# A change to a kernel

A Trainium2 kernel in Tile. Each change is traced through the code before it is run; then its result is given, and at the end why.

## The inputs

From the reference program:

~~~python
D_MODEL = 1024
BATCH = 1
SEQ = 512
DEPTH = 2
GRID_W = 64
CTX_LEN = 256
N_EVEN = (DEPTH + 1) // 2
N_ODD = DEPTH // 2
MLA_HEADS = 8
QK_NOPE_DIM = 64
QK_ROPE_DIM = 32
QK_HEAD_DIM = QK_NOPE_DIM + QK_ROPE_DIM
V_HEAD_DIM = 64
Q_LORA_RANK = 384
KV_LORA_RANK = 256
QK_SCALE = QK_HEAD_DIM ** -0.5
ROPE_BASE = 10000.0
BLOCK_Q = 128
CONV_GROUPS = 8
CONV_GROUP_DIM = 64
CONV_DIM = CONV_GROUPS * CONV_GROUP_DIM
CONV_WIDTH = 3
CONV_OFFSET = Q_LORA_RANK + KV_LORA_RANK + QK_ROPE_DIM
IN_PROJ_DIM = CONV_OFFSET + 3 * CONV_DIM
MIX_OUT_DIM = MLA_HEADS * V_HEAD_DIM + CONV_DIM
FOURIER_GROUPS = 4
FOURIER_GROUP_DIM = D_MODEL // FOURIER_GROUPS
D_FF = ((8 * D_MODEL + 3 * 256 - 1) // (3 * 256)) * 256
EPS = 1e-6
kernel_name = "hybrid_mla_shortconv_fnet_dit_block"
_drawn_inputs = setup_inputs
def setup_inputs(seed: int = 0) -> dict:
    key = jax.random.key(seed)
    ks = jax.random.split(key, 24)
    nrm = jax.random.normal
    f32 = jnp.float32
    D = D_MODEL
    return {
        "x": nrm(ks[0], (BATCH, SEQ, D), f32),
        "c": nrm(ks[1], (BATCH, D), f32),
        "ctx": nrm(ks[2], (BATCH, CTX_LEN, D), f32),
        "c_ctx": nrm(ks[3], (D,), f32),
        "ada_w": nrm(ks[4], (DEPTH, D, 6 * D), f32) * D ** -0.5,
        "ada_b": nrm(ks[5], (DEPTH, 6 * D), f32) * 0.01,
        "norm1_g": 1.0 + 0.02 * nrm(ks[6], (DEPTH, D), f32),
        "norm2_g": 1.0 + 0.02 * nrm(ks[7], (DEPTH, D), f32),
        "w_in": nrm(ks[8], (N_EVEN, D, IN_PROJ_DIM), f32) * D ** -0.5,
        "q_norm_g": 1.0 + 0.02 * nrm(ks[9], (N_EVEN, Q_LORA_RANK), f32),
        "kv_norm_g": 1.0 + 0.02 * nrm(ks[10], (N_EVEN, KV_LORA_RANK), f32),
        "w_uq": nrm(ks[11], (N_EVEN, Q_LORA_RANK, MLA_HEADS * QK_HEAD_DIM), f32) * Q_LORA_RANK ** -0.5,
        "w_ukv": nrm(ks[12], (N_EVEN, KV_LORA_RANK, MLA_HEADS * (QK_NOPE_DIM + V_HEAD_DIM)), f32) * KV_LORA_RANK ** -0.5,
        "q_gain": 1.0 + 0.02 * nrm(ks[13], (N_EVEN, QK_HEAD_DIM), f32),
        "k_gain": 1.0 + 0.02 * nrm(ks[14], (N_EVEN, QK_HEAD_DIM), f32),
        "conv_w": nrm(ks[15], (N_EVEN, CONV_WIDTH, CONV_DIM), f32) * CONV_WIDTH ** -0.5,
        "w_o": nrm(ks[16], (N_EVEN, MIX_OUT_DIM, D), f32) * MIX_OUT_DIM ** -0.5,
        "w_fourier": nrm(ks[17], (N_ODD, D, D), f32) * D ** -0.5,
        "ffn_w1": nrm(ks[18], (DEPTH, D, D_FF), f32) * D ** -0.5,
        "ffn_w3": nrm(ks[19], (DEPTH, D, D_FF), f32) * D ** -0.5,
        "ffn_w2": nrm(ks[20], (DEPTH, D_FF, D), f32) * D_FF ** -0.5,
    }
def setup_inputs(seed=0):
    import zlib
    import numpy as np
    out = dict(_drawn_inputs(seed))
    spreads = {}
    factors = {'ctx': 5.537,
     'norm2_g': 3.807,
     'q_norm_g': 8.0,
     'kv_norm_g': 8.0,
     'q_gain': 8.0,
     'k_gain': 8.0}
    for name, (base, spread) in spreads.items():
        noise = np.random.default_rng([zlib.crc32(name.encode()), seed]).standard_normal(out[name].shape)
        drawn = base * np.exp(spread * noise) if base else spread * noise
        out[name] = __import__('jax').numpy.asarray(drawn.astype(out[name].dtype))
    for name, factor in factors.items():
        out[name] = (out[name] * factor).astype(out[name].dtype)
    return out
~~~

## The kernel

This version passes the check below. Parts that the changes do not touch are left out, as marked.

~~~python
from contextlib import ExitStack
import numpy as np
import concourse.bass as bass
import concourse.tile as tile
from concourse import bass_utils, mybir
from concourse._compat import with_exitstack
F32 = mybir.dt.float32
F32R = mybir.dt.float32r
BF16 = mybir.dt.bfloat16
I32 = mybir.dt.int32
AF = mybir.ActivationFunctionType
ALU = mybir.AluOpType
AX = mybir.AxisListType
P = 128
D = 1024
KT = 8
T = 512
L = 256
H = 8
NOPE = 64
ROPE = 32
HD = 96
QL = 384
KVL = 256
DFF = 2816
FT = DFF // P
HFT = FT // 2
EPS = 1e-6
QK_SCALE = HD ** -0.5
C_N1, C_N2, C_AB, C_QN, C_KVN, C_CW, C_QK, C_MASK = 0, 16, 32, 128, 131, 133, 145, 147
NCOL = 148
RAW = 6
RING = 5
NPE = 1
WARM = 4
WARM2 = 10
WARM3 = 3
WARM4 = 8
CTX_DOTS = 2
ORDER = (1, 2, 3, 4, 0, 5, 6, 7)
A0 = 1
WO_DOTS = 3
FUP = 11
FUP2 = 4
WF_AHEAD = 5
class Ordered:
    def __init__(self, tc, eng):
        self.tc, self.eng, self.on = tc, eng, False
    def __getattr__(self, name):
        fn = getattr(self.eng, name)
        def call(*args, **kw):
            ins = fn(*args, **kw)
            return self.tc.keep_in_program_order(ins) if self.on else ins
        return call
class Core:
    def __init__(self, tc):
        self.tensor, self.vector, self.scalar = (Ordered(tc, e) for e in (tc.nc.tensor, tc.nc.vector, tc.nc.scalar))
        self.gpsimd, self.sync = tc.nc.gpsimd, tc.nc.sync
    def ordered(self, on, *names):
        for nm in names:
            getattr(self, nm).on = on
@with_exitstack
def backbone(ctx: ExitStack, tc: tile.TileContext, a, out):
    nc = Core(tc)
    PSUM = bass.MemoryType.PSUM
    def pool(name, bufs=1, side="left"):
        return tc.alloc_tile_pool(name=name, bufs=bufs, side=side, reuse_waits="tile")
    const = ctx.enter_context(tc.tile_pool(name="const", bufs=1))
    rawp = ctx.enter_context(tc.tile_pool(name="rawp", bufs=RAW))
    ps = {}
    def psum(name):
        if ps:
            ps["pool"].release()
        ps["pool"] = tc.alloc_tile_pool(name=name, bufs=1, space=PSUM, reuse_waits="tile")
    def ps2(name):
        return ps["pool"].tile([P, 2, 512], F32, tag="s2", name=name, bufs=3)
    def ps1(name):
        return ps["pool"].tile([P, 512], F32, tag="b", name=name, bufs=2)
    psum("ps_a")
    def load(src, name):
        t = rawp.tile([P, src.shape[1]], F32, tag="raw", name=name)
        nc.sync.dma_start(out=t, in_=src)
        return t
    def f(ap):
        return ap.bitcast(F32)
    def split(hi, lo, src):
        nc.scalar.copy(hi, src)
        nc.vector.tensor_sub(lo, src, f(hi))
    def mm3(o, l, r, start, stop):
        nc.tensor.matmul(o, l[0], r[0], start=start, stop=False)
        nc.tensor.matmul(o, l[0], r[1], start=False, stop=False)
        nc.tensor.matmul(o, l[1], r[0], start=False, stop=stop)
    def wsplit(wpool, src, name, r_=None):
        if r_ is None:
            r_ = load(src, name)
        n = r_.shape[1]
        hi = wpool.tile([P, n], F32R, tag="whi", name=name + "h")
        lo = wpool.tile([P, n], F32R, tag="wlo", name=name + "l")
        split(hi, lo, r_)
        return hi, lo
    def step(it, n=1):
        for _ in range(n):
            next(it, None)
    ccs = const.tile([P, KT, 2], F32, name="ccs")
    nc.sync.dma_start(out=ccs, in_=a["cc"])
    ident = const.tile([P, P], F32, name="ident")
    nc.sync.dma_start(out=ident, in_=a["ident"])
    cols = const.tile([P, NCOL], F32, name="cols")
    ones = const.tile([P, P], F32, name="ones")
    nc.vector.memset(ones, 1.0)
    nc.scalar.activation(ccs, ccs, AF.Silu)
    pe_id = const.tile([64, ROPE], F32, name="pe_id")
    def col(base, n=1):
        return cols[:, base:base + n]
    x = const.tile([P, KT, T], F32, name="x")
    csil = const.tile([P, D], F32, name="csil")
    junk = const.tile([P, D], BF16, name="junk")
    mod = const.tile([P, 2, 48], F32, name="mod")
    cmod = const.tile([P, 16], F32, name="cmod")
    amod = const.tile([P, 2, 2, KT], F32, name="amod")
    camod = const.tile([P, KT], F32, name="camod")
    def silu_rows(which):
        o = ps2(f"cb{which}")
        for i in range(KT):
            one = ccs[:, i, which:which + 1]
            nc.tensor.matmul(o[:, i // 4, (i % 4) * P:(i % 4 + 1) * P], one.broadcast_to([P, P]), ident, start=True, stop=True)
        return o
    def dot(dst, w, vec):
        tc.keep_in_program_order(
            nc.vector.scalar_tensor_tensor(junk, w, 1.0, vec, op0=ALU.mult, op1=ALU.mult, accum_out=dst))
    def dot_pool(dst, w, vec):
        for s in (slice(0, 512), slice(512, 1024)):
            tc.keep_in_program_order(nc.gpsimd.tensor_mul(w[:, s], w[:, s], vec[:, s]))
            yield
        tc.keep_in_program_order(nc.gpsimd.tensor_add(w[:, 0:512], w[:, 0:512], w[:, 512:1024]))
        yield
        tc.keep_in_program_order(nc.scalar.activation(junk[:, 0:512], w[:, 0:512], AF.Identity, accum_out=dst))
    def scale_cols(dst, sc, gain):
        nc.vector.scalar_tensor_tensor(dst, sc, 1.0, gain, op0=ALU.add, op1=ALU.mult)
    def ada_chunk(l, chunk, by_pool=False):
        m = chunk * 8
        for i in range(8):
            w = load(a["ada"][l, m + i], f"ada{l}_{m + i}")
            if by_pool:
                yield from dot_pool(mod[:, l, m + i:m + i + 1], w, csil)
            else:
                dot(mod[:, l, m + i:m + i + 1], w, csil)
                yield
        nc.vector.tensor_add(mod[:, l, m:m + 8], mod[:, l, m:m + 8], col(C_AB + 48 * l + m, 8))
        if chunk in (1, 4):
            which = 0 if chunk == 1 else 1
            scale_cols(amod[:, l, which, :], mod[:, l, m:m + 8], col((C_N1, C_N2)[which] + 8 * l, 8))
    def small(name, n):
        t = const.tile([P, 32], F32, tag="small", name=name, bufs=6)
        return t[:, :n]
    def rsqrt(dst, v, n, name):
        s = const.tile([P, 64], F32, tag="rs_s", name=name + "s", bufs=2)
        t = const.tile([P, 64], F32, tag="rs_t", name=name + "t", bufs=2)
        s, t = s[:, :n], t[:, :n]
        nc.scalar.activation(s, v, AF.Sqrt)
        nc.vector.reciprocal(s, s)
        nc.vector.scalar_tensor_tensor(t, s, -0.5, s, op0=ALU.mult, op1=ALU.mult)
        nc.vector.tensor_mul(t, t, v)
        nc.vector.scalar_tensor_tensor(dst, t, 1.5, s, op0=ALU.add, op1=ALU.mult)
    def rsqrt_dve(dst, v, n, name):
        y = const.tile([P, 64], F32, tag="rs_s", name=name + "s", bufs=2)[:, :n]
        t = const.tile([P, 64], F32, tag="rs_t", name=name + "t", bufs=2)[:, :n]
        nc.vector.tensor_scalar(y.bitcast(I32), v.bitcast(I32), 1, None, op0=ALU.arith_shift_right)
        nc.vector.tensor_scalar(y.bitcast(I32), y.bitcast(I32), -1.0, float(0x5F3759DF), op0=ALU.mult, op1=ALU.add)
        for j in range(3):
            nc.vector.scalar_tensor_tensor(t, y, -0.5, y, op0=ALU.mult, op1=ALU.mult)
            nc.vector.tensor_mul(t, t, v)
            nc.vector.scalar_tensor_tensor(dst if j == 2 else y, t, 1.5, y, op0=ALU.add, op1=ALU.mult)
    class Sums:
        def __init__(self, wp, n, name, bufs=2, chains=1):
            self.wp, self.name, self.seen, self.i, self.bufs = wp, name, set(), 0, bufs
            self.accs = [wp.tile([P, n], F32, tag="nacc", name=f"{name}acc{i}", bufs=2) for i in range(chains)]
        def add(self, src, t0, t1, last=False):
            chain = self.i % len(self.accs)
            self.i += 1
            a_ = self.accs[chain][:, t0:t1]
            if (chain, t0) in self.seen:
                sq = self.wp.tile([P, t1 - t0], F32, tag="nsq", name=f"{self.name}sq{self.i}", bufs=self.bufs)
                nc.scalar.activation(sq, src, AF.Square)
                if last:
                    self.accs.append(sq)
                else:
                    nc.vector.tensor_add(a_, a_, sq)
            else:
                nc.scalar.activation(a_, src, AF.Square)
                self.seen |= {(chain, t0), (chain, (t0 + t1) // 2)}
        def mean(self, t0, t1, width, dst):
            nt = (t1 - t0) // P
            st = ps1(f"{self.name}st{t0}")
            for t in range(nt):
                s = slice(t0 + t * P, t0 + (t + 1) * P)
                for acc in self.accs:
                    nc.tensor.matmul(st[:, t:t + 1], acc[:, s], ones[:, 0:1], start=acc is self.accs[0], stop=acc is self.accs[-1])
            nc.vector.tensor_scalar(dst, st[:, :nt], 1.0 / width, EPS, op0=ALU.mult, op1=ALU.add)
        def rstd(self, t0, t1, fill=lambda: None, rr=None):
            nt = (t1 - t0) // P
# ... lines 202 to 205 left out
            if rr is None:
                rr = self.wp.tile([P, nt, P], F32, tag="nt", name=f"{self.name}rr{t0}", bufs=2)
# ... lines 208 to 210 left out
            for t in range(nt):
                nc.tensor.transpose(rb[:, t * P:(t + 1) * P], rr[:, t, :], ident)
            return rb[:, 0:t1 - t0]
    def norm_apply(wp, src, rb, A, sh, hi, lo, t0, t1, name):
        def low(k, t):
            nc.vector.scalar_tensor_tensor(lo[:, k, t0:t1], t, sh[:, k:k + 1], f(hi[:, k, t0:t1]), op0=ALU.add, op1=ALU.subtract)
        late = []
        for k in range(KT):
            t = wp.tile([P, t1 - t0], F32, tag="nt", name=f"{name}t{k}", bufs=2)
            nc.vector.scalar_tensor_tensor(t, src[:, k, t0:t1], A[:, k:k + 1], rb, op0=ALU.mult, op1=ALU.mult)
            nc.scalar.activation(hi[:, k, t0:t1], t, AF.Identity, bias=sh[:, k:k + 1])
            if late:
                low(*late.pop())
            late.append((k, t))
        low(*late.pop())
    mixp = pool("mixp")
    mix = mixp.tile([P, KT, T], F32, name="mix")
# ... lines 228 to 230 left out
    h_hi = p1.tile([P, KT, T], F32R, name="h_hi")
    h_lo = p1.tile([P, KT, T], F32R, name="h_lo")
    early = pool("early", side="right")
    xn = early.tile([P, KT, T], F32, name="xn")
    def warm(n):
        o = ps1("warm")
        for i in range(n):
            nc.tensor.matmul(o[:, 0:P], ones, ones, start=True, stop=True)
    nc.ordered(True, "vector", "scalar", "tensor")
    for kk in range(4):
        nc.sync.dma_start(out=x[:, 2 * kk:2 * kk + 2, :], in_=a["xT"][:, 2 * kk:2 * kk + 2, :])
    ccsil = p1.tile([P, D], F32, name="ccsil")
    warm(WARM)
# ... lines 244 to 251 left out
    def pair_cols(m_, k):
        return m_[:, 0:16].rearrange("p (two k) -> p two k", two=2)[:, :, k]
    def mod_load(k):
        if k < NPE:
            rows[k] = [load(a["adap"][k, hh], f"adap{k}_{hh}") for hh in range(2)]
        else:
            rows[k] = [load(a["ada"][0, base + k], f"ada0_{base + k}") for base in (0, 8)]
        rows[k].append(load(a["wqkv"][k], f"wqkv{k}"))
    mod_ps = {}
    def mod_pe(k):
        o = ps1(f"mp{k}")
        for j in range(2):
            for i in range(8):
                nc.tensor.matmul(o[:, 2 * j:2 * j + 2], rows[k][j][:, i * P:(i + 1) * P], ccs[:, i, :], start=(i == 0), stop=(i == 7))
                yield
        mod_ps[k] = o[:, 0:4].rearrange("p (s v) -> p s v", v=2)
    def mod_dot(k, i):
        m = k + 8 * i
        dot(mod0[:, m:m + 1], rows[k][i], csil)
    def mod_finish(k):
        b_ = pair_cols(cols[:, C_AB:C_AB + 16], k)
        if k < NPE:
            nc.vector.tensor_add(pair_cols(cmod, k), mod_ps[k][:, :, 1], b_)
            mk = mod_ps[k][:, :, 0]
        else:
            mk = pair_cols(mod0, k)
        nc.vector.scalar_tensor_tensor(amod0[:, k:k + 1], mk[:, 1:2], bias1[:, k:k + 1], col(C_N1 + k), op0=ALU.add, op1=ALU.mult)
        nc.vector.tensor_add(mod0[:, k:k + 1], mk[:, 0:1], b_[:, 0:1])
    qw = {}
    def qkv_split(k):
        r_ = rows[k][2]
        wh = wr.tile([P, 704], F32R, tag="whi", name=f"wqkvh{k}")
        wl = wr.tile([P, 640], F32R, tag="wlo", name=f"wqkvl{k}")
        nc.scalar.copy(wh[:, 0:672], r_)
        nc.vector.tensor_sub(wl, r_[:, 0:640], f(wh[:, 0:640]))
        nc.vector.tensor_sub(wh[:, 672:704], r_[:, 640:672], f(wh[:, 640:672]))
        qw[k] = wh, wl
    def hi_lo_affine(hk, lk, src, scale, bias, n, name):
        t = p1.tile([P, n], F32, tag="nt", name=name, bufs=2)
        nc.scalar.activation(t, src, AF.Identity, scale=scale, bias=bias)
        nc.scalar.activation(hk, src, AF.Identity, scale=scale, bias=bias)
        return lambda: nc.vector.tensor_sub(lk, t, f(hk))
    order = ORDER
    sums = Sums(early, T, "nx", 4, 2)
    mod_load(order[0])
    nc.sync.dma_start(out=cols, in_=a["cols"])
    nc.sync.dma_start(out=pe_id, in_=a["pe_id"])
    for k in range(KT):
        sums.add(x[:, k, :], 0, T)
# ... lines 301 to 304 left out
    bias1 = p1.tile([P, KT], F32, name="bias1")
# ... lines 306 to 308 left out
    def xnk(k):
        nc.vector.tensor_mul(xn[:, k, :], x[:, k, :], rb)
    mod_dot(order[0], 1)
    nc.vector.tensor_scalar_add(bias1, col(C_AB + 8, KT), 1.0)
    xnk(order[0])
    mod_finish(order[0])
# ... lines 315 to 319 left out
    for n, k in enumerate(order):
# ... lines 321 to 347 left out
        for i in range(2):
            nc.tensor.matmul(ppe, wh[:, 640:704], r[i], start=(n == 0 and i == 0), stop=(n == 7 and i == 1))
    nc.ordered(False, "vector", "scalar", "tensor")
    cq_hi = pk.tile([P, 3, T], F32R, name="cq_hi")
    cq_lo = pk.tile([P, 3, T], F32R, name="cq_lo")
    cl_hi = pk.tile([P, 2, T], F32R, name="cl_hi")
    cl_lo = pk.tile([P, 2, T], F32R, name="cl_lo")
    cc_hi = pk.tile([P, 2, L], F32R, name="cc_hi")
    cc_lo = pk.tile([P, 2, L], F32R, name="cc_lo")
    pe_f = pk.tile([64, T + L], F32, name="pe_f")
    eps_q = pk.tile([P, 4], F32, name="eps_q")
    mkv = pk.tile([P, 6], F32, name="mkv")
    rkv = pk.tile([P, 6], F32, name="rkv")
    def gain_split(src, g, hi, lo):
        nc.scalar.activation(hi, src, AF.Identity, scale=g)
        nc.vector.scalar_tensor_tensor(lo, src, g, f(hi), op0=ALU.mult, op1=ALU.subtract)
    srcs = [(f"wc{ct}_{w}", a["wconv"][ct, w]) for ct in range(3) for w in range(3)]
    srcs += [(f"wkvc{c}", a["wkvc"][c]) for c in range(3)]
# ... lines 366 to 368 left out
    def fetch(n=1):
        for _ in range(n):
            if len(stream) < len(srcs):
                nm, src = srcs[len(stream)]
                stream.append(wsplit(wr, src, nm))
    def weight():
        taken.append(stream[len(taken)])
        return taken[-1]
    fetch(2)
    sq_q, sq_kv = Sums(p1, T, "sq"), None
    for i in range(3):
        gain_split(pq[i], col(C_QN + i), cq_hi[:, i, :], cq_lo[:, i, :])
        sq_q.add(pq[i], 0, T)
    sq_q.mean(0, T, QL, eps_q)
    nc.vector.tensor_scalar_mul(eps_q, eps_q, EPS)
    sq_kv = Sums(p1, T, "skv")
    for i in range(2):
        gain_split(pkv[i], col(C_KVN + i), cl_hi[:, i, :], cl_lo[:, i, :])
        sq_kv.add(pkv[i], 0, T)
    sq_kv.mean(0, T, KVL, mkv[:, 0:4])
# ... lines 389 to 392 left out
    def conv(ct, side_work):
        def one(which, o):
            w = weight()
            for k in range(KT):
                s = slice(k * P, (k + 1) * P)
                mm3(o, (w[0][:, s], w[1][:, s]), (h_hi[:, k, :], h_lo[:, k, :]), k == 0, k == 7)
            fetch()
            side_work()
# ... lines 401 to 404 left out
        cs = p1.tile([P, T], F32, tag="nsq", name=f"cs{ct}", bufs=2)
        nc.scalar.copy(cs, ocu[:, 0, :])
        one(2, ocu[:, 1, :])
        z = cv.tile([P, T + 2], F32, tag="z", name=f"z{ct}", bufs=1)
# ... lines 409 to 411 left out
        y = p1.tile([P, T], F32, tag="nt", name=f"y{ct}", bufs=2)
        w0 = C_CW + 3 * ct
        nc.scalar.activation(y, z[:, 0:T], AF.Identity, scale=col(w0))
        nc.vector.scalar_tensor_tensor(y, z[:, 1:T + 1], col(w0 + 1), y, op0=ALU.mult, op1=ALU.add)
        nc.vector.scalar_tensor_tensor(y, z[:, 2:T + 2], col(w0 + 2), y, op0=ALU.mult, op1=ALU.add)
        nc.vector.tensor_mul(mix[:, ct, :], ob, y)
    ctxT = ctxp.tile([P, KT, L], F32, name="ctxT")
    hc_hi = ctxp.tile([P, KT, L], F32R, name="hc_hi")
    hc_lo = ctxp.tile([P, KT, L], F32R, name="hc_lo")
    nc.sync.dma_start(out=ctxT, in_=a["ctxT"])
    s_ = Sums(p1, L, "nc")
    for k in range(KT):
        s_.add(ctxT[:, k, :], 0, L)
    def ctx_work():
        for k in range(NPE, KT):
            for base in (0, 8):
                w = load(a["ada"][0, base + k], f"adac{base + k}")
                dot(cmod[:, base + k:base + k + 1], w, ccsil)
                yield
            nc.vector.tensor_add(pair_cols(cmod, k), pair_cols(cmod, k), pair_cols(cols[:, C_AB:C_AB + 16], k))
        scale_cols(camod, cmod[:, 8:16], col(C_N1, 8))
        rc = s_.rstd(0, L)
        yield
        norm_apply(p1, ctxT, rc, camod, cmod, hc_hi, hc_lo, 0, L, "nc")
        yield
# ... lines 437 to 452 left out
    for m in range(2):
        gain_split(ckv[m], col(C_KVN + m), cc_hi[:, m, :], cc_lo[:, m, :])
        sc_.add(ckv[m], 0, L)
    nc.gpsimd.memset(pe_f[32:64, T:T + L], 0.0)
# ... lines 457 to 465 left out
    vv_last = last.tile([P, 6, P], F32R, name="vv_last")
    tok = pool("tok", side="right")
    q_tok = tok.tile([P, H, 4, HD], F32, name="q_tok")
    k_tok = tok.tile([P, H, 6, HD], F32, name="k_tok")
    hp = pool("heads", side="right")
    lived = pool("lived", side="right")
    vv = lived.tile([P, 6, H, P], F32R, name="vv")
    qsc = lived.tile([P, 4, H], F32, name="qsc")
    rope_t = lived.tile([P, 2, 4, ROPE], F32, name="rope_t")
    nc.sync.dma_start(out=rope_t, in_=a["rope"])
    grep = lived.tile([P, 4, ROPE], F32, name="grep")
    nc.sync.dma_start(out=grep, in_=a["grep"])
    gtab = lived.tile([P, 4, 4, ROPE], F32, name="gtab")
    for i in range(4):
        g_b = grep[:, i:i + 1, :].broadcast_to([P, 4, ROPE])
        nc.gpsimd.tensor_mul(gtab[:, i, :, :], rope_t[:, i % 2, :, :], g_b)
    def swap(ap):
        v = ap.rearrange("p n (b h e) -> p n b h e", b=2, h=2)
        return v[:, :, :, 0, :], v[:, :, :, 1, :]
    ssq = lived.tile([P, 4, H], F32, name="ssq")
    rq = lived.tile([P, 4, H], F32, name="rq")
    def uq_tile(t, uq, eng):
# ... lines 488 to 494 left out
        sq = pk.tile([P, 768], F32, tag="qsq", name=f"qsq{t}", bufs=2)
# ... lines 496 to 498 left out
        nc.vector.reduce_sum(ssq[:, t, :], sq.rearrange("p (h d) -> p h d", h=H), axis=AX.X)
        nc.vector.tensor_scalar(ssq[:, t, :], ssq[:, t, :], 1.0 / HD, eps_q[:, t:t + 1], op0=ALU.mult, op1=ALU.add)
        qr = q_tok[:, :, t, NOPE:HD]
        xq = pk.tile([P, H, ROPE], F32, tag="xq", name=f"xq{t}", bufs=1)
# ... lines 503 to 508 left out
    def q_scale(t0, t1, how):
        r_, v, q_ = (w[:, t0:t1, :].rearrange("p t h -> p (t h)") for w in (rq, ssq, qsc))
        how(r_, v, (t1 - t0) * H, f"rq{t0}")
        nc.vector.tensor_scalar_mul(q_, r_, QK_SCALE)
    kpe = lived.tile([P, 6, ROPE], F32, name="kpe")
    kr = lived.tile([P, 6, ROPE], F32, name="kr")
    kpe_ss = lived.tile([P, 6], F32, name="kpe_ss")
    ksc = lived.tile([P, 6, H], F32, name="ksc")
    rk = lived.tile([P, 6, H], F32, name="rk")
    rkk = lived.tile([P, 6, H], F32, name="rkk")
    def kpe_work():
        kpe_ps = ps1("kpe_ps")
        for t in range(6):
            nc.tensor.matmul(kpe_ps[:, t * ROPE:(t + 1) * ROPE], pe_f[:, t * P:(t + 1) * P], pe_id, start=True, stop=True)
        nc.scalar.copy(kpe, kpe_ps[:, 0:6 * ROPE].rearrange("p (t r) -> p t r", t=6))
        nc.vector.tensor_mul(kr, kpe, kpe)
        nc.vector.reduce_sum(kpe_ss, kr, axis=AX.X)
        kr2 = pk.tile([P, H, ROPE], F32, tag="xq", name="kr2", bufs=1)[:, 0:4, :]
# ... lines 527 to 532 left out
    def ukv_work():
        ukv = [weight() for k in range(2)]
        for t in range(6):
# ... lines 536 to 542 left out
            for par in range(2):
# ... lines 544 to 546 left out
                nc.scalar.activation(hi, vs, AF.Identity, scale=r_)
                nc.vector.scalar_tensor_tensor(lo, vs, r_, f(hi), op0=ALU.mult, op1=ALU.subtract)
            nc.scalar.copy(k_tok[:, :, t, 0:NOPE], o[:, 0, :].rearrange("p (h d) -> p h d", h=H))
            sq = pk.tile([P, 512], F32, tag="qsq", name=f"ksq{t}", bufs=2)
            nc.scalar.activation(sq, o[:, 0, :], AF.Square, scale=r_)
            nc.vector.reduce_sum(ksc[:, t, :], sq.rearrange("p (h d) -> p h d", h=H), axis=AX.X)
            nc.vector.tensor_scalar(ksc[:, t, :], ksc[:, t, :], kpe_ss[:, t:t + 1], 1.0 / HD, op0=ALU.add, op1=ALU.mult)
    def k_scale():
        kf = ksc.rearrange("p t h -> p (t h)")
        nc.vector.tensor_scalar(kf, kf, EPS, None, op0=ALU.add)
        rsqrt(rk.rearrange("p t h -> p (t h)"), kf, 6 * H, "rk")
        nc.vector.tensor_mul(rkk, rk, rkv.rearrange("p (t o) -> p t o", o=1).broadcast_to([P, 6, H]))
    def scale_k(h, eng):
        kh = k_tok[:, h]
        eng.tensor_mul(kh[:, :, NOPE:HD], kr, rk[:, :, h:h + 1].broadcast_to([P, 6, ROPE]))
        eng.tensor_mul(kh[:, :, 0:NOPE], kh[:, :, 0:NOPE], rkk[:, :, h:h + 1].broadcast_to([P, 6, NOPE]))
    def scale_q(h, eng, t0=0, t1=4):
        qh = q_tok[:, h, t0:t1]
        eng.tensor_mul(qh, qh, qsc[:, t0:t1, h:h + 1].broadcast_to([P, t1 - t0, HD]))
    def residual(m, o, g_, t0=0, t1=T):
        nc.vector.scalar_tensor_tensor(x[:, m, t0:t1], o, g_, x[:, m, t0:t1], op0=ALU.mult, op1=ALU.add)
    heads, pts, probs, outs = {}, {}, {}, {}
    pin = tc.keep_in_program_order
    PARTS = {"q": (0, 4), "qa": (0, 2), "qb": (2, 4), "k0": (0, 3), "k1": (3, 6)}
    def prep(h, nm, bank):
# ... lines 572 to 574 left out
        if key not in heads:
            n = T if q else 768
            heads[key] = (hp.tile([HD, n], F32R, tag=nm[0] + "Th", name=f"{nm}Th{h}", bufs=2),
                          hp.tile([HD, n], F32R, tag=nm[0] + "Tl", name=f"{nm}Tl{h}", bufs=2))
# ... lines 579 to 585 left out
        pin(nc.scalar.activation(hi[:, d], o, AF.Identity, scale=g_))
        return lambda: pin(nc.vector.scalar_tensor_tensor(lo[:, d], o, g_, f(hi[:, d]), op0=ALU.mult, op1=ALU.subtract))
    kpe_work()
    ukv_work()
# ... lines 590 to 609 left out
    s_ps = [ps["pool"].tile([P, 1024], F32, name=f"s_ps{i}") for i in range(2)][::-1]
    t_ps = [ps["pool"].tile([P, 512], F32, name=f"t_ps{i}") for i in range(2)]
    h_ps, pv_ps = (ps["pool"].tile([P, 512], F32, name=nm) for nm in ("h_ps", "pv_ps"))
    def scores(i):
        h, t = divmod(i, 4)
        (qh, ql), (kh, kl) = heads[h, "q"], heads[h, "k"]
        s = slice(t * P, (t + 1) * P)
        o = s_ps[i % 2]
        for c0, n in ((0, 512), (512, 256)):
            d = slice(c0, c0 + n)
            pin(nc.tensor.matmul(o[:, d], qh[:, s], kh[:, d], start=True, stop=False))
            pin(nc.tensor.matmul(o[:, d], qh[:, s], kl[:, d], start=False, stop=False))
            pin(nc.tensor.matmul(o[:, d], ql[:, s], kh[:, d], start=False, stop=True))
    def top(i):
        m = pp_.tile([P, 2], F32, tag="m", name=f"m{i}", bufs=5)
        pin(nc.vector.reduce_max(m[:, 0:1], s_ps[i % 2][:, 0:768], axis=AX.X, negate=True))
        probs[i] = m
    def soft(i):
        m = probs[i]
        p_ = pp_.tile([P, 768], F32, tag="p", name=f"p{i}", bufs=3)
        pin(nc.scalar.activation(p_, s_ps[i % 2][:, 0:768], AF.Exp, bias=m[:, 0:1], accum_out=m[:, 1:2]))
        probs[i] = m, p_
    def normalise(i):
        m, p_ = probs[i]
        pin(nc.vector.reciprocal(m[:, 1:2], m[:, 1:2]))
        pin(nc.gpsimd.tensor_scalar(p_, p_, m[:, 1:2], 1.0, op0=ALU.mult, op1=ALU.mult))
        probs[i] = p_
    def transp(i, half):
        h, t = divmod(i, 4)
        if t == 0 and half == 0:
            pts[h] = (ap_.tile([P, 6, T], F32R, tag="pth", name=f"pth{h}", bufs=2),
                      ap_.tile([P, 6, T], F32R, tag="ptl", name=f"ptl{h}", bufs=2))
# ... lines 642 to 647 left out
        pin(nc.scalar.copy(hi, ov))
        return lambda: pin(nc.vector.tensor_sub(lo, ov, f(hi)))
    def values(h, c0, c1):
        ph, pl = pts[h]
        if c0 == 0:
            outs[h] = pv_ps
        o = outs[h]
        for c in range(c0, c1):
            v = vv_last[:, c, :] if h == H - 1 else vv[:, c, h, :]
            pin(nc.tensor.matmul(o, v, ph[:, c, :], start=(c == 0), stop=False))
            pin(nc.tensor.matmul(o, v, pl[:, c, :], start=False, stop=(c == 5)))
    def head_out(h):
        o = outs.pop(h)
        pair, r0 = h // 2, 64 * (h % 2)
        main, part = slice(r0, r0 + 64), slice(64 - r0, 128 - r0)
        av = mix[:, 4 + pair, :]
        pin(nc.scalar.copy(av[main], o[part]))
        pin(nc.vector.tensor_add(av[main], o[main], av[main]))
    NI = 4 * H
# ... lines 667 to 691 left out
    def ada2():
        yield from ada_chunk(0, 3, True)
        yield
        yield from ada_chunk(0, 4)
# ... lines 696 to 721 left out
    end_hl = [convh.tile([P, 2, T], F32R, name=f"end_{nm}") for nm in ("hi", "lo")]
    mix_hl = [ap_.tile([P, 6, T], F32R, tag=tag, name=f"mix_{tag}", bufs=2) for tag in ("pth", "ptl")]
    mixs = []
    def mix_split(k):
        hi, lo = (w[:, k, :] for w in mix_hl) if k < 6 else (w[:, k - 6, :] for w in end_hl)
        split(hi, lo, mix[:, k, :])
        mixs.append((hi, lo))
    def last_tile(i):
        for fn in [transp(i, half) for half in range(2)]:
            fn()
# ... lines 732 to 737 left out
    last_tile(NI - 2)
    ring = pool("ring", RING, side="right")
    last_tile(NI - 1)
    wo = [wsplit(ring, a["wo"][m], f"wo{m}") for m in range(4)]
    o_ps = s_ps[0].rearrange("p (two n) -> p two n", two=2)
    def bank(o, i, t0, t1):
        if t1 - t0 == T:
            return o[:, i, :]
        return o[t0 // (t1 - t0)][:, 0, i * (t1 - t0):(i + 1) * (t1 - t0)]
    def out_proj(o, w, i, k0, k1, t0=0, t1=T):
        for k in range(k0, k1):
            s = slice(k * P, (k + 1) * P)
            mm3(bank(o, i, t0, t1), (w[0][:, s], w[1][:, s]), [v[:, t0:t1] for v in mixs[k]], k == 0, k == 7)
# ... lines 751 to 756 left out
    def normed(name, l, which, sums=None):
        hi = main.tile([P, KT, T], F32R, tag="hh", name=name + "hi")
        lo = main.tile([P, KT, T], F32R, tag="hl", name=name + "lo")
        sums = sums or Sums(main, T, name)
        def finish(t0, t1, rb_=None):
            if rb_ is None:
                rb_ = sums.rstd(t0, t1)
            norm_apply(main, x, rb_, amod[:, l, which, :], mod[:, l, 24 * which:24 * which + 8], hi, lo, t0, t1, f"{name}{t0}")
        return hi, lo, sums, finish
    HALVES = ((0, T // 2), (T // 2, T))
    nf = normed("nf0", 0, 1)
    for k in range(4, KT):
        mix_split(k)
    for mp in range(KT // 2):
        o = o_ps if not mp else ps2(f"o{mp}") if mp < 3 else [ps2(f"o{mp}_{half}") for half in range(2)]
        if mp in (1, 2):
            wo += [wsplit(ring, a["wo"][2 * mp + 2 + i], f"wo{2 * mp + 2 + i}") for i in range(2)]
        step(m2, WO_DOTS if mp < 3 else 100)
        for t0, t1 in (HALVES if mp == 3 else [(0, T)]):
# ... lines 776 to 788 left out
    def gated(l, half):
        return [gfn.tile([P, HFT, T], F32R, tag=nm, name=f"{nm}{l}_{half}") for nm in ("gh", "gl")]
    def ffn_w(l, half, j, nm):
        return wsplit(ring, a[nm][l, half * HFT + j], f"{nm}{l}_{half}_{j}")
    def gate(sl, up_, g_, j):
        if up_ is not None:
            nc.vector.tensor_mul(sl, up_, sl)
        split(g_[0][:, j, :], g_[1][:, j, :], sl)
    def ffn(l, nf_, after, filler, nfill, first=None):
        hh, hl = nf_[0], nf_[1]
        it = filler
        for half in range(2):
            gh, gl = first[0] if first and half == 0 else gated(l, half)
            def up(fts, halves, ws=None):
# ... lines 803 to 812 left out
                for j in fts:
                    sl = gfn.tile([P, T], F32, tag="sl", name=f"sl{l}_{half}_{j}", bufs=2)
# ... lines 815 to 827 left out
            for mp in range(KT // 2):
                last = half == 1 and mp == KT // 2 - 1 and not nxt
                o = [ps2(f"f2{l}_{half}_{mp}_{i}") for i in range(2)] if last else ps2(f"f2{l}_{half}_{mp}")
                ws = [[wsplit(ring, a["w2"][l, half, 2 * mp + i][:, c0 * P:c1 * P], f"w2{l}_{half}_{2 * mp + i}_{c0}")
                       for c0, c1 in ((0, 6), (6, 11))] for i in range(2)]
                for t0, t1 in (HALVES if last else [(0, T)]):
                    for i in range(2):
                        m = 2 * mp + i
                        for k in range(HFT):
                            w, s = ws[i][k // 6], slice((k % 6) * P, (k % 6 + 1) * P)
                            mm3(bank(o, i, t0, t1), (w[0][:, s], w[1][:, s]), (gh[:, k, t0:t1], gl[:, k, t0:t1]), k == 0, k == HFT - 1)
                    for i in range(2):
                        m = 2 * mp + i
                        residual(m, bank(o, i, t0, t1), mod[:, l, 40 + m:41 + m], t0, t1)
                        if half == 1:
                            if nxt:
                                nxt(m)
                            else:
                                nc.sync.dma_start(out=out[:, m, t0:t1], in_=x[:, m, t0:t1])
                step(it, nfill)
        step(it, 1000)
    def fill0():
        yield from ada_chunk(0, 5)
        for chunk in range(6):
            yield from ada_chunk(1, chunk)
    g1, sh1 = amod[:, 1, 0, :], mod[:, 1, 0:8]
    gained = {}
    def gain_x():
        sums = Sums(main, T, "nm1")
        hi = main.tile([P, KT, T], F32R, tag="hh", name="nm1hi")
        lo = main.tile([P, KT, T], F32R, tag="hl", name="nm1lo")
        gained.update(sums=sums, hi=hi, lo=lo)
        def block(m):
            sums.add(x[:, m, :], 0, T)
            gain_split(x[:, m, :], g1[:, m:m + 1], hi[:, m, :], lo[:, m, :])
        return block
    ffn(0, nf, gain_x, fill0(), 3)
    fo = pool("fourier", side="right")
    dft = [w.rearrange("p (j c) -> p j c", j=2) for w in wsplit(ring, a["dft"], "dft")]
    ct_ = [w.rearrange("p (j c) -> p j c", j=4) for w in wsplit(ring, a["ctab"], "ctab")]
    st_ = [w.rearrange("p (j c) -> p j c", j=4) for w in wsplit(ring, a["stab"], "stab")]
    v1h = gfn.tile([P, 4, 4, 256], F32R, tag="gh", name="v1h")
    v1l = gfn.tile([P, 4, 4, 256], F32R, tag="gl", name="v1l")
    pairs = fo.tile([P, KT + 2, 2], F32, name="pairs")
    nc.gpsimd.memset(pairs, 0.0)
    nc.vector.tensor_scalar_mul(pairs[:, 0:KT, 0], sh1, float(np.sqrt(T)))
    nc.vector.tensor_add(pairs[:, KT:KT + 2, 0], f(dft[0][:, :, 128]), f(dft[1][:, :, 128]))
    pairs_h = fo.tile([P, KT + 2, 2], F32R, name="pairs_h")
    pairs_l = fo.tile([P, KT + 2, 2], F32R, name="pairs_l")
    split(pairs_h, pairs_l, pairs)
    def first(o, t, gs):
        s = slice(t * P, (t + 1) * P)
        for g in gs:
            for j in range(2):
                mm3(o[:, g // 2, (g % 2) * 256:(g % 2) * 256 + 256], [gained[nm][:, 2 * g + j, s] for nm in ("hi", "lo")],
                    (dft[0][:, j, :], dft[1][:, j, :]), j == 0, j == 1)
    v1_ps = [ps2(f"v1_{t}") for t in range(2)]
    for t in range(2):
        first(v1_ps[t], t, range(3))
    rtok = fo.tile([P, 4], F32, name="rtok")
    gained["sums"].mean(0, T, D, rtok)
    rsqrt(rtok, rtok, 4, "rtok")
    for t in range(4):
        if t < 2:
            first(v1_ps[t], t, (3,))
            o = v1_ps[t]
        else:
            o = ps2(f"v1_{t}")
            first(o, t, range(4))
        ov = o.rearrange("p two n -> p (two n)")
        gain_split(ov, rtok[:, t:t + 1], v1h[:, t].rearrange("p g c -> p (g c)"), v1l[:, t].rearrange("p g c -> p (g c)"))
    z_hl = [main.tile([P, 9 * 258 + 1024], F32R, tag=tag, name=f"z_{tag}") for tag in ("hh", "hl")]
    zh_, zl_ = (w[:, 0:9 * 258].rearrange("p (j n) -> p j n", j=9) for w in z_hl)
    extra = [w[:, 9 * 258:] for w in z_hl]
    zs = []
    for j in range(9):
        if j % 2 == 0:
            o2 = ps2(f"z{j}")
        rows = 4 if j == 8 else P
        zo = o2[0:rows, j % 2, 0:258]
        tab = st_ if 4 <= j < 8 else ct_
        for t in range(4):
            if j == 8:
                w = (v1h[:, t, :, 128], v1l[:, t, :, 128])
            else:
                c0 = 0 if j < 4 else 128
                w = (v1h[:, t, j % 4, c0:c0 + 128], v1l[:, t, j % 4, c0:c0 + 128])
            mm3(zo, w, (tab[0][:, t, :], tab[1][:, t, :]), t == 0, t == 3 and tab is st_)
        for i in range(0 if tab is st_ else 2):
            if j < 4:
                w = [w[:, i, 0:128] for w in dft], [w[:, 2 * j + i, :] for w in (pairs_h, pairs_l)]
            else:
                w = [w[:, i:KT:2, 0] for w in (pairs_h, pairs_l)], [w[:, KT + i, :] for w in (pairs_h, pairs_l)]
            mm3(zo[:, 0:2], *w, False, i == 1)
        zh, zl = zh_[0:rows, j, :], zl_[0:rows, j, :]
        split(zh, zl, zo)
        zs.append((zh, zl))
    wn = rawp.tile([4, D], F32, tag="raw", name="wn")
    nc.sync.dma_start(out=wn, in_=a["wnyq"])
    wnh = fo.tile([4, D], F32R, name="wnh")
    wnl = fo.tile([4, D], F32R, name="wnl")
    split(wnh, wnl, wn)
    nf = normed("nf1", 1, 1)
    g2, sh2 = amod[:, 1, 1, :], mod[:, 1, 24:32]
    g_first = gated(1, 0)
    xa = [w[:, HFT - KT:HFT, :] for w in g_first]
    bias_sb = fo.tile([P, 4], F32, name="bias_sb")
    b_acc = [fo.tile([P, P], F32, tag="b_acc", name=f"b_acc{i}", bufs=2) for i in range(4)]
    rtab = fo.tile([P, T], F32, name="rtab")
    def wf_prep(m):
        w = load(a["wf"][m], f"wf{m}")
        wa, wb = w[:, 0:512], w[:, 512:1024]
        pm = rawp.tile([P, 1024], F32, tag="raw", name=f"pm{m}")
        nc.vector.tensor_add(pm[:, 0:512], wa, wb)
        nc.vector.scalar_tensor_tensor(pm[:, 512:1024], wa, col(C_MASK), wb, op0=ALU.mult, op1=ALU.subtract)
        return pm
    pms = [wf_prep(m) for m in range(KT)]
    split(*extra, pms[WF_AHEAD])
    wfs = [wsplit(ring, None, f"wf{m}", pms[m]) for m in range(WF_AHEAD)] + [extra]
    w_raw, w_first, late = [], [], []
    def first_w():
        j, i = divmod(len(w_first), 2)
        nm = ("w1", "w3")[i]
        w = load(a[nm][1, j], f"{nm}1_0_{j}")
        w_first.append(wsplit(ring, None, f"{nm}1_0_{j}", w))
        w_raw.append(w.rearrange("p (k c) -> p k c", c=P))
        nc.gpsimd.tensor_mul(w_raw[-1], w_raw[-1], sh2.rearrange("p (k o) -> p k o", o=1).broadcast_to([P, KT, P]))
    def first_bias(n):
        nc.vector.reduce_sum(b_acc[n], w_raw[n].rearrange("p k c -> p c k"), axis=AX.X)
    def follow(m):
        gain_split(x[:, m, :], g2[:, m:m + 1], xa[0][:, m, :], xa[1][:, m, :])
        nf[2].add(x[:, m, :], 0, T, m == KT - 1)
    nc.ordered(True, "vector")
    for m in range(KT):
        if m + WF_AHEAD + 1 < KT:
            wfs.append(wsplit(ring, None, f"wf{m + WF_AHEAD + 1}", pms[m + WF_AHEAD + 1]))
        elif len(w_first) < 2:
            first_w()
        wh, wl = wfs[m]
        o = ps2(f"fo{m}")
        op_, om = o[:, 0, 0:258], o[:, 1, 0:258]
        ms = slice(m * P, (m + 1) * P)
        for g in range(4):
            s = slice(512 + g * P, 512 + (g + 1) * P)
            mm3(om, (wh[:, s], wl[:, s]), zs[4 + g], g == 0, g == 3)
        for g in range(4):
            s = slice(g * P, (g + 1) * P)
            mm3(op_, (wh[:, s], wl[:, s]), zs[g], g == 0, False)
        mm3(op_, (wnh[:, ms], wnl[:, ms]), zs[8], False, True)
        mi = main.tile([P, 258], F32, tag="nt", name=f"mi{m}", bufs=2)
        nc.scalar.copy(mi, om)
        tt = gfn.tile([P, T], F32, tag="sl", name=f"tt{m}", bufs=2)
        nc.vector.tensor_sub(tt[:, 0:257], op_[:, 0:257], mi[:, 0:257])
        nc.vector.tensor_add(tt[:, 257:512][:, ::-1], op_[:, 1:256], mi[:, 1:256])
        if late:
            follow(late.pop())
        residual(m, tt, mod[:, 1, 16 + m:17 + m])
        late.append(m)
    first_w()
    follow(late.pop())
    f_ps = [ps2(f"f1_first{j}") for j in range(2)]
    def first_up():
        for j, i, k0, k1 in ((0, 0, 0, 7), (0, 1, 0, 7), (0, 0, 7, 8), (0, 1, 7, 8), (1, 0, 0, 8), (1, 1, 0, 8)):
            for k in range(k0, k1):
                mm3(f_ps[j][:, i, :], [v[:, k * P:(k + 1) * P] for v in w_first[2 * j + i]], [v[:, k, :] for v in xa], k == 0, k == 7)
                yield
    nc.ordered(True, "tensor")
    products = first_up()
    step(products, FUP)
    def fill():
        first_w()
        step(products, FUP2)
    rr = gfn.tile([P, 4, P], F32, tag="sl", name="nf1rr", bufs=2)
    rb1 = nf[2].rstd(0, T, fill, rr)
    step(products, 100)
    nc.ordered(False, "tensor")
    nc.scalar.copy(rtab, rb1)
    first_bias(0)
    first_bias(1)
    nf[3](*HALVES[0], rb1[:, 0:T // 2])
    w_next = {(2, nm): ffn_w(1, 0, 2, nm) for nm in ("w1", "w3")}
    nf[3](*HALVES[1], rb1[:, T // 2:T])
    b_ps = ps1("f1_bias")
    for j in range(2):
        if j:
            first_bias(2)
            first_bias(3)
        for n in (2 * j, 2 * j + 1):
            nc.tensor.matmul(b_ps[:, n:n + 1], b_acc[n], ones[:, 0:1], start=True, stop=True)
        nc.vector.tensor_copy(bias_sb[:, 2 * j:2 * j + 2], b_ps[:, 2 * j:2 * j + 2])
        t1, t3 = (gfn.tile([P, T], F32, tag="sl", name=f"first{j}_{i}", bufs=2) for i in range(2))
        nc.vector.tensor_mul(t1, f_ps[j][:, 0, :], rtab)
        nc.scalar.activation(t1, t1, AF.Silu, bias=bias_sb[:, 2 * j:2 * j + 1])
        nc.vector.tensor_mul(t3, f_ps[j][:, 1, :], rtab)
        nc.vector.scalar_tensor_tensor(t1, t3, bias_sb[:, 2 * j + 1:2 * j + 2], t1, op0=ALU.add, op1=ALU.mult)
        gate(t1, None, g_first, j)
    nc.ordered(False, "vector")
    ffn(1, nf, lambda: None, iter(()), 0, (g_first, w_next))
    fo.release()
    main.release()
    ring.release()
    convh.release()
    last.release()
    gfn.release()
    ps["pool"].release()
def _constants():
# ... lines 1034 to 1055 left out
    for v in (np.cos(ang), np.sin(ang)):
        v = v / np.sqrt(512.0)
        v[:, 257] = 0.0
        out.append(v)
    out[1][:, 0] = 0.0
    out[1][:, 256] = 0.0
    out = [np.ascontiguousarray(v.astype(np.float32).reshape(4, P, 258).transpose(1, 0, 2).reshape(P, 1032)) for v in out]
    return rope, np.ascontiguousarray(dft), out[0], out[1]
def _layout(inp):
    A = np.ascontiguousarray
    g = {k: np.asarray(v) for k, v in inp.items()}
    r = {}
    def feat(v):
        return v.reshape(-1, P).T
    r["pe_id"] = np.concatenate([np.eye(ROPE, dtype=np.float32)] * 2, axis=0)
    qk = np.zeros((P, 2), np.float32)
# ... lines 1072 to 1110 left out
    r["w2"] = A(g["ffn_w2"].reshape(2, 2, HFT, P, KT, P).transpose(0, 1, 4, 3, 2, 5).reshape(2, 2, KT, P, HFT * P))
    wf = g["w_fourier"][0].reshape(4, 256, D)
    both = np.zeros((2, 4, P, D), np.float32)
    both[0] = wf[:, 0:128]
    both[1, :, 1:] = wf[:, 255:128:-1]
    r["wf"] = A(both.reshape(2, 4, P, KT, P).transpose(3, 2, 0, 1, 4).reshape(KT, P, 1024))
    r["wnyq"] = A(wf[:, 128])
    return r
def kernel(**inputs):
    import concourse.bacc as _bacc
    nc = _bacc.Bacc("TRN2", target_bir_lowering=False, num_devices=1)
    arrays = _layout(inputs)
    aps = {k: nc.dram_tensor("in_" + k, v.shape, F32, kind="ExternalInput").ap() for k, v in arrays.items()}
    out = nc.dram_tensor("out_x", (P, KT, T), F32, kind="ExternalOutput").ap()
    with tile.TileContext(nc) as tc:
        backbone(tc, aps, out)
    res = bass_utils.run_bass_kernel_spmd(nc, [{"in_" + k: v for k, v in arrays.items()}], core_ids=[0])
    got = np.asarray(res.results[0]["out_x"])
    return np.ascontiguousarray(got.transpose(2, 1, 0).reshape(1, T, D))
~~~

## The check

Each version is built for the chip and then run in the instruction-level simulator with its race detector on. The run must end, and the outputs must be finite and agree with the reference within bounds. A version can fail by a data race, a semaphore race, a deadlock, NaN or inf, wrong values, a read of memory that it has not written, or a refusal by the build. The simulator fills memory that was never written with NaN and refuses most reads of bytes that still belong to an earlier tile. Tile gives a tile its slot at its first write; tiles of one tag take their slots in the order in which the code first writes them, while other ready work may be reordered; a deadlock over slots is found when the kernel is built. The race detector takes semaphore waits and drains, with what follows from them, as order. Queue order serves between TensorE's matmuls and transposes, except in the row-tile case below; on another engine it does not order a compute instruction's write after an earlier compute instruction's read, whatever the distance. It also counts as data races, when nothing orders them, two engines on one PSUM bank and 32-partition quadrant, reads included; two matmuls from different row tiles of one tiling mode into one bank and quadrant; and two Pool instructions in which different Q7 cores both read or both write the same 16 partitions, the cores being counted from each operand's start partition. A wait on an engine's compute instruction covers its earlier compute instructions. Most reads of SBUF or PSUM bytes last written under another tensor's name are refused, padding included.

## Change 1, to the kernel above

~~~diff
--- before.py
+++ after.py
@@ -40,9 +40,9 @@
 ORDER = (1, 2, 3, 4, 0, 5, 6, 7)
 A0 = 1
 WO_DOTS = 3
-FUP = 11
+FUP = 9
 FUP2 = 4
-WF_AHEAD = 5
+PM_EARLY = 4
 class Ordered:
     def __init__(self, tc, eng):
         self.tc, self.eng, self.on = tc, eng, False
@@ -881,10 +881,25 @@
             for j in range(2):
                 mm3(o[:, g // 2, (g % 2) * 256:(g % 2) * 256 + 256], [gained[nm][:, 2 * g + j, s] for nm in ("hi", "lo")],
                     (dft[0][:, j, :], dft[1][:, j, :]), j == 0, j == 1)
+    pms, wfs = {}, {}
+    def wf_prep(m):
+        w = load(a["wf"][m], f"wf{m}")
+        wa, wb = w[:, 0:512], w[:, 512:1024]
+        pm = rawp.tile([P, 1024], F32, tag="raw", name=f"pm{m}")
+        nc.vector.tensor_add(pm[:, 0:512], wa, wb)
+        nc.vector.scalar_tensor_tensor(pm[:, 512:1024], wa, col(C_MASK), wb, op0=ALU.mult, op1=ALU.subtract)
+        pms[m] = pm
+    def wf_split(m):
+        wfs[m] = wsplit(ring, None, f"wf{m}", pms.pop(m))
+    for m in range(PM_EARLY):
+        wf_prep(m)
+    for m in range(2):
+        wf_split(m)
     v1_ps = [ps2(f"v1_{t}") for t in range(2)]
     for t in range(2):
         first(v1_ps[t], t, range(3))
     rtok = fo.tile([P, 4], F32, name="rtok")
+    nc.ordered(True, "vector", "scalar")
     gained["sums"].mean(0, T, D, rtok)
     rsqrt(rtok, rtok, 4, "rtok")
     for t in range(4):
@@ -896,6 +911,13 @@
             first(o, t, range(4))
         ov = o.rearrange("p two n -> p (two n)")
         gain_split(ov, rtok[:, t:t + 1], v1h[:, t].rearrange("p g c -> p (g c)"), v1l[:, t].rearrange("p g c -> p (g c)"))
+        if t == 1:
+            for m in range(PM_EARLY, 6):
+                wf_prep(m)
+    wn = rawp.tile([4, D], F32, tag="raw", name="wn")
+    nc.sync.dma_start(out=wn, in_=a["wnyq"])
+    wnh = fo.tile([4, D], F32R, name="wnh")
+    wnl = fo.tile([4, D], F32R, name="wnl")
     z_hl = [main.tile([P, 9 * 258 + 1024], F32R, tag=tag, name=f"z_{tag}") for tag in ("hh", "hl")]
     zh_, zl_ = (w[:, 0:9 * 258].rearrange("p (j n) -> p j n", j=9) for w in z_hl)
     extra = [w[:, 9 * 258:] for w in z_hl]
@@ -922,11 +944,15 @@
         zh, zl = zh_[0:rows, j, :], zl_[0:rows, j, :]
         split(zh, zl, zo)
         zs.append((zh, zl))
-    wn = rawp.tile([4, D], F32, tag="raw", name="wn")
-    nc.sync.dma_start(out=wn, in_=a["wnyq"])
-    wnh = fo.tile([4, D], F32R, name="wnh")
-    wnl = fo.tile([4, D], F32R, name="wnl")
-    split(wnh, wnl, wn)
+        if j == 1:
+            wfs[5] = extra
+            split(*extra, pms.pop(5))
+        if j in (2, 4):
+            wf_prep(5 + j // 2)
+        if j == 6:
+            split(wnh, wnl, wn)
+            wf_split(2)
+    nc.ordered(False, "scalar")
     nf = normed("nf1", 1, 1)
     g2, sh2 = amod[:, 1, 1, :], mod[:, 1, 24:32]
     g_first = gated(1, 0)
@@ -934,16 +960,6 @@
     bias_sb = fo.tile([P, 4], F32, name="bias_sb")
     b_acc = [fo.tile([P, P], F32, tag="b_acc", name=f"b_acc{i}", bufs=2) for i in range(4)]
     rtab = fo.tile([P, T], F32, name="rtab")
-    def wf_prep(m):
-        w = load(a["wf"][m], f"wf{m}")
-        wa, wb = w[:, 0:512], w[:, 512:1024]
-        pm = rawp.tile([P, 1024], F32, tag="raw", name=f"pm{m}")
-        nc.vector.tensor_add(pm[:, 0:512], wa, wb)
-        nc.vector.scalar_tensor_tensor(pm[:, 512:1024], wa, col(C_MASK), wb, op0=ALU.mult, op1=ALU.subtract)
-        return pm
-    pms = [wf_prep(m) for m in range(KT)]
-    split(*extra, pms[WF_AHEAD])
-    wfs = [wsplit(ring, None, f"wf{m}", pms[m]) for m in range(WF_AHEAD)] + [extra]
     w_raw, w_first, late = [], [], []
     def first_w():
         j, i = divmod(len(w_first), 2)
@@ -957,10 +973,11 @@
     def follow(m):
         gain_split(x[:, m, :], g2[:, m:m + 1], xa[0][:, m, :], xa[1][:, m, :])
         nf[2].add(x[:, m, :], 0, T, m == KT - 1)
-    nc.ordered(True, "vector")
+    for m in (3, 4):
+        wf_split(m)
     for m in range(KT):
-        if m + WF_AHEAD + 1 < KT:
-            wfs.append(wsplit(ring, None, f"wf{m + WF_AHEAD + 1}", pms[m + WF_AHEAD + 1]))
+        if m < 2:
+            wf_split(m + 6)
         elif len(w_first) < 2:
             first_w()
         wh, wl = wfs[m]
~~~

### Trace

1. Hunks in order.
- Constants: `FUP` goes from 11 to 9, `WF_AHEAD` goes away, and `PM_EARLY = 4` arrives.
- Before `v1_ps`: `pms` and `wfs` become dicts, `wf_prep` and `wf_split` are defined, preps 0..3 and splits 0,1 run. These use `rawp` tag "raw" (6 slots) and `ring` tags "whi"/"wlo" (5 slots each).
- `nc.ordered(True, "vector", "scalar")` now stands before `gained["sums"].mean`.
- After t == 1 of the v1 loop: preps 4 and 5. Then `wn` (tag "raw") is loaded, and `wnh`/`wnl` are declared.
- z loop: j=1 splits pm5 into `extra`; j=2 and j=4 prepare 6 and 7; j=6 splits `wn` and pm2. After the loop scalar ordering goes off and vector ordering stays on.
- The old block of eight preps, five splits and the extra split is removed.
- Before the m loop: splits 3 and 4; in the loop m=0,1 split 6,7.

2. Names. `WF_AHEAD` was read in the preps' block and in the m loop; both reads are gone. `wfs` gets keys 0,1 (early), 5 (j=1), 2 (j=6), 3,4 (before the loop), 6,7 (m=0,1). The loop reads `wfs[m]` for 0..7, and 6 and 7 are present by m=6. Each `pms.pop` happens once, after its prep. `elif len(w_first) < 2` is reached from m=2 as before, since 2+5+1=8 was the old limit. This closes.

3. Do the early preps 0..3 fit in six raw slots? The loads of dft, ctab and stab are raw tiles released by their splits. Then w0, pm0, w1, pm1, w2, pm2, w3, pm3 are first written in that order. Each w is dead after its `scalar_tensor_tensor`. The peak is at pm3: pm0, pm1, pm2, w3, pm3 = 5. Vector is not ordered here, so nothing else is held. It fits.

4. Ring slots. dft, ctab and stab hold three of five; wf0 and wf1 take the other two. The next ring tile is wf2 at j=6. Is a slot free by then? dft is read in `first`, in the `pairs` add, and in the corrections for `j < 4`; at j=4..7 `range(0 if tab is st_ else 2)` is empty, and j=8 reads only `pairs_h`/`pairs_l`. So dft's last read is the j=3 product, ahead of j=6, and no vector work behind j=6 is needed for it. After that, wf3 and wf4 take the slots of ctab and stab after j=8. The order closes. wf6 and wf7 follow the uses of wf0 and wf1 in trips m=0,1. wf6 is split at the top of m=0, before wf0's use. Slots then are wf0,1,2,3,4 = 5 (wf5 lives in `extra`), so wf6 needs wf0's release. wf0's readers are matmuls of m=0, which need no vector work behind that split: zs, wnh and the PSUM slot come from earlier splits. Tensor is not ordered there. The passing code had the same five plus wf6 under ordered vector, and this wait is satisfiable by the above.

5. Raw slots from preps 4 and 5 on, now with vector and scalar pinned. pm0 and pm1 are released by unpinned splits. At t == 1: pm2, pm3, w4, pm4, then w5, pm5. The peak is pm2, pm3, pm4, w5, pm5 = 5; after w5 dies, 4. `wn` makes 5: pm2, pm3, pm4, pm5, wn.

6. z loop, j=0: no raw tile. j=1: `split(*extra, pms.pop(5))` reads pm5 for the last time; 4 remain: pm2, pm3, pm4, wn. j=2: `wf_prep(6)` writes w6 (5) and pm6 (6); w6 dies, so 5 remain: pm2, pm3, pm4, wn, pm6. j=3: nothing.

7. j=4: `wf_prep(7)` loads w7, the sixth slot. Then `nc.vector.tensor_add(pm[:, 0:512], wa, wb)` is the first write of pm7 and reads w7, so w7 cannot be gone. A seventh slot is asked of `bufs=RAW` = 6. Who can release one?
- w7: its last reader is pm7's own second instruction.
- wn: released by `split(wnh, wnl, wn)` at j=6, whose second half is `nc.vector.tensor_sub`.
- pm2: released by `wf_split(2)` at j=6, also ending in a vector `tensor_sub`.
- pm3, pm4: splits after the z loop, on vector.
- pm6: split at m=0, on vector.

8. May one of those subtractions move ahead of pm7's add? `Ordered.__getattr__` wraps every call in `tc.keep_in_program_order(ins)` while `on` is true. Vector was switched on before `mean` and is not switched off after the loop (`nc.ordered(False, "scalar")` names scalar alone). So all five subtractions are pinned behind pm7's add, and the add waits for a slot that only they free. It is a cycle independent of timing.

9. Could the count be off by one, given that the old code wrote eight pm tiles in a row into the same six slots? There, pm0..pm4 plus w5 also filled six before pm5. But `nc.ordered(True, "vector")` came only after the splits, so the split of pm0 was ready work that could be scheduled before pm5's add. The removed block thus relied on free vector order, which the new span lacks. `wn` is truly in the tag: `rawp.tile([4, D], F32, tag="raw", name="wn")`, written by its DMA before w6. Seven stands.

10. Remaining places. The `extra` region lies past column 9*258 of the z tiles, disjoint from `zh_`/`zl_`. `wnh`/`wnl` are written at j=6 and read from m=0. `FUP` = 9 only moves steps of `products`, and `step(products, 100)` drains all 48. The moved preps use SBUF operands on vector, legal as before. The left-out lines of `rstd` do not bear on step 7.

11. Weighing: data flow and names hold, and ring slots resolve. The raw tag needs seven live tiles at j=4 under pinned vector order, with every release behind the waiting write. This is certain on every schedule and would be found when slots are assigned at build. The forecast is a deadlock.

Verdict before the run: it deadlocks (chance of passing: 3 in 100).

### Result

The version deadlocked.

~~~text
DeadlockException: Deadlock detected!
Tile pm7_6024 (needed by I-6025, InstTensorTensor from kernel.py::52) is waiting for a slot of tag 'raw' of pool 'rawp' (bufs=6); all of that tag's slots are held by pm2_5764, pm3_5769, pm4_5850, pm6_5984, wf7_6022, wn_5912.
Tile fo0_6120 (needed by I-6121, InstMatmult from kernel.py::52) is waiting for a slot of tag 's2' of pool 'ps_c' (bufs=3); all of that tag's slots are held by z4_6007, z6_6041, z8_6076.
Tile wf4h_6112 (needed by I-6114, InstTensorCopy from kernel.py::52) is waiting for a slot of tag 'whi' of pool 'ring' (bufs=5); all of that tag's slots are held by stabh_5738, wf0h_5772, wf1h_5776, wf2h_6058, wf3h_6108.
If the tiles on a line above must be live at the same time, raise bufs= for their tag or give some of them another tag.
  line 1142, in kernel: with tile.TileContext(nc) as tc:
~~~

## Trying a fix

Steps 7 and 8 found this: pm7 waits on six raw slots held by pm2, pm3, pm4, pm6, wf7 and wn; the fo0 and wf4h lines follow behind it. A repair must end one of those tiles before pm7; moving only wn's split leaves wf2's ring order alone.

~~~diff
--- before.py
+++ after.py
@@ -950,6 +950,7 @@
         if j in (2, 4):
             wf_prep(5 + j // 2)
+        if j == 3:
+            split(wnh, wnl, wn)
         if j == 6:
-            split(wnh, wnl, wn)
             wf_split(2)
     nc.ordered(False, "scalar")
~~~

With wn split at j=3, pm2, pm3, pm4 and pm6 remain at j=4; the wf7 load makes five and pm7 six, exactly RAW. The split needs only its DMA, placed before the loop, and nothing pinned behind it. wf2 still waits only for dft, last read at j=3. The remaining risk is a later fault the first deadlock hid, in the pinned scalar span or the ring; the printed order shows none. Chance of passing: 88 in 100.

The patched version passed the check.

The run confirms that ending `wn` before pm7 removes the cycle; the patched version was not run on a chip. The patch cures the fault and keeps every part of the change. In the pinned order, vector and scalar now wait for the `wn` load at j=3. "A repair must end one of those tiles" is too strong: another tag for `wn` would also free a slot, if space allows.

## Why change 1 failed

The rule, from the stated slot behaviour and from `Ordered`, is that a pinned first write cannot wait for a slot that only work pinned behind it frees. Before the change the eight preps and the splits of pm0 to pm5 stood ahead of `nc.ordered(True, "vector")`, so a split that was ready could be scheduled before the next add.

On a chip. The build stops while the instructions are being ordered, so no program exists and nothing reaches a chip.

The trace in hindsight. Steps 5 to 8 decided it.

Step 10 is false in "drains all 48". `first_up` yields 7+7+1+1+8+8 = 32 times. Nothing in the finding rests on it.

The result settles that `wn` holds a slot of the tag and that pm0 and pm1 had left it. No deciding step used a left-out line.

To carry over. When a change pins an engine to program order around tiles of a shared tag, or moves their first writes into such a span, count the live tiles at each first write. Where the count would pass `bufs`, the slot must be freed by work that does not stand behind that write in the pinned order.
